# A change to a kernel

A Trainium2 kernel in raw Bass. Each change is traced through the code before it is run; then its result is given, and at the end why.

## The inputs

From the reference program:

~~~python
D_MODEL = 1024
BATCH = 1
SEQ = 1024
DEPTH = 1
MEM_LEN = 256
NORM_EPS = 1e-6
MLA_HEADS = 8
MLA_NOPE_DIM = 64
MLA_ROPE_DIM = 32
MLA_QK_DIM = MLA_NOPE_DIM + MLA_ROPE_DIM
MLA_V_DIM = 64
MLA_Q_RANK = 192
MLA_KV_RANK = 128
ROPE_BASE = 10000.0
Q_BLOCK = 128
HG_HEADS = 4
HG_KEY_DIM = 128
HG_VAL_DIM = 128
HG_CHUNK = 64
MLA_WIDTH = MLA_HEADS * MLA_V_DIM
HG_FWIDTH = HG_HEADS * HG_KEY_DIM
HG_WIDTH = HG_HEADS * HG_VAL_DIM
MIX_WIDTH = MLA_WIDTH + HG_WIDTH
IN_SIZES = (MLA_Q_RANK, MLA_KV_RANK, MLA_ROPE_DIM, HG_FWIDTH, HG_FWIDTH, HG_FWIDTH, HG_WIDTH, HG_WIDTH)
IN_WIDTH = sum(IN_SIZES)
X_HEADS = 4
X_HEAD_DIM = D_MODEL // X_HEADS
MOE_GROUPS = 8
MOE_PER_GROUP = 8
MOE_EXPERTS = MOE_GROUPS * MOE_PER_GROUP
MOE_TOP_K = 2
MOE_HIDDEN = 256
MOE_BLOCK = 128
_first_inputs = first_inputs
SSM_GROUP = 16
SSM_WIDTH = D_MODEL // 2
SSM_GROUPS = SSM_WIDTH // SSM_GROUP
SSM_STATE = 64
CONV_WIDTH = D_MODEL
CONV_K = 3
D_FF = 4 * D_MODEL
DT_MIN = 1e-3
DT_MAX = 1e-1
def setup_inputs(seed=0):
    out = dict(first_inputs(seed))
    for name, value in second_inputs(seed + 1).items():
        if name != "x":
            out[name + "_2"] = value
    return out
def setup_inputs(seed=0):
    import zlib
    import numpy as np
    out = dict(_drawn_inputs(seed))
    spreads = {}
    factors = {'norm_ffn': 8.0,
     'moe_w_group': 3.831,
     'moe_b_group': 8.0,
     'moe_w_expert': 4.103,
     'moe_b_expert': 8.0,
     'moe_w_gate': 3.809,
     'moe_w_up': 3.583,
     'moe_w_down': 3.585,
     'norm_mix_g_2': 59.373,
     'b_in_2': 59.419,
     'lam_re_2': 64.0,
     'lam_im_2': 64.0,
     'log_dt_2': 64.0,
     'ssm_b_re_2': 64.0,
     'ssm_b_im_2': 64.0,
     'ssm_c_re_2': 64.0,
     'ssm_c_im_2': 64.0,
     'ssm_d_2': 200.0,
     'w_glu_a_2': 3.276,
     'w_glu_b_2': 23.905,
     'conv_b_2': 200.0,
     'norm_mlp_g_2': 200.0,
     'norm_final_g_2': 22.885}
    for name, (base, spread) in spreads.items():
        noise = np.random.default_rng([zlib.crc32(name.encode()), seed]).standard_normal(out[name].shape)
        drawn = base * np.exp(spread * noise) if base else spread * noise
        out[name] = jnp.asarray(drawn.astype(out[name].dtype))
    for name, factor in factors.items():
        out[name] = (out[name] * factor).astype(out[name].dtype)
    return out
~~~

## The kernel

This version passes the check below. Parts that the changes do not touch are left out, as marked.

~~~python
import math
from contextlib import ExitStack
import numpy as np
import concourse.bass as bass
from concourse import mybir
P = 128
F32 = mybir.dt.float32
F32R = mybir.dt.float32r
BF16 = mybir.dt.bfloat16
I32 = mybir.dt.int32
ALU = mybir.AluOpType
ACT = mybir.ActivationFunctionType
AX = mybir.AxisListType.X
T = 1024
NT = T // P
D = 1024
KD = D // P
EPS = 1e-6
CH = 512
# ... lines 20 to 22 left out
HALF = ROPE // 2
ROPE_BASE = 10000.0
HH, HK = 4, 128
LEVELS = 7
# ... lines 27 to 29 left out
G, PG, E, EH = 8, 8, 64, 256
# ... lines 31 to 46 left out
    def __init__(self, eng, sem, tally):
        self.eng, self.sem, self.tally = eng, sem, tally
# ... lines 49 to 67 left out
    def hold_sem(self, name):
        return self.ctx.enter_context(self.nc.semaphore(name))
    def recycle(self, most=60):
        if len(self.live) > most:
            self.spent += self.live
            self.live = []
# ... lines 74 to 92 left out
    rows = a["x"][0].rearrange("(m p) d -> p m d", p=P)
    c.x_in = [c.hold_sem(f"x{m}_in") for m in range(NT)]
    c.gain_in = c.hold_sem("first_gain_in")
# ... lines 96 to 127 left out
def norm_transpose(c, name, src, dst, gain, tiles, keep=None):
# ... lines 129 to 131 left out
        junk = sbuf(ctx, nc, f"{name}_junk", [P, D])
        ssq = sbuf(ctx, nc, f"{name}_ssq", [P, tiles])
        rstd = sbuf(ctx, nc, f"{name}_rstd", [P, tiles])
        normed = sbuf(ctx, nc, f"{name}_normed", [P, 2, D])
        ps = psum(ctx, nc, f"{name}_ps", 4)
        squared, scale_ready, row_ready, turned, evacuated = [
            c.sem(f"{name}_{x}") for x in ("squared", "scale_ready", "row_ready", "turned", "evacuated")]
# ... lines 139 to 185 left out
def norm_split(c, name, src, dst, gain, tiles, room=None, loads=(), arrived=None, fetch=None,
               gain_in=None, ahead=None, first=None, stream=None, following=None, sums_of=None):
# ... lines 188 to 192 left out
    rows = lambda n: blocks[n][0][:, blocks[n][1]]
    part = lambda n, i: blocks[n][2][i][:, :, blocks[n][1] * P:(blocks[n][1] + 1) * P]
    with ExitStack() as ctx:
        ssq = sbuf(ctx, nc, f"{name}_ssq", [P, tiles])
        rstd = sbuf(ctx, nc, f"{name}_rstd", [P, tiles])
        if room is None:
            room = sbuf(ctx, nc, f"{name}_room", [P, 3 * D])[:]
        junk, normed = room[:, 2 * D:3 * D], room[:, 0:2 * D].rearrange("p (b d) -> p b d", b=2)
        ps = psum(ctx, nc, f"{name}_ps", 8)
        summed, rooted, inverted, row_ready, turned, high_ready, evacuated = [c.sem(f"{name}_{x}") for x in (
            "summed", "rooted", "inverted", "row_ready", "turned", "high_ready", "evacuated")]
# ... lines 204 to 207 left out
        sums = lambda m: ps[:, 2 * (m % 4):2 * (m % 4) + 2, :].rearrange("p b (k t) -> p (b k) t", t=P)
# ... lines 209 to 309 left out
    def __init__(self, w, rows, src, evacuate, engine, tokens=None, then=None, finish=None, after=0,
                 ready=None, tiles=None, places=None):
        self.tiles, self.places = tiles, places
        self.w, self.rows, self.evacuate, self.engine, self.then = w, rows, evacuate, engine, then
        self.src, self.nk, self.finish, self.after, self.ready = src, w.shape[1], finish, after, ready
        self.tokens = tokens or (lambda b: slice(b * P, (b + 1) * P))
class Stream:
    def __init__(self, c, ctx, name, kp=2, cuts=2, at=None):
        self.c, self.kp, self.cuts, self.started, self.precut = c, kp, cuts, 0, 0
        raw, cut = [P, 2, kp, CH], [P, cuts, 2, kp, CH]
# ... lines 320 to 328 left out
    def begin(self, sp, jobs):
        for s, (_, _, w) in enumerate(self.pieces(jobs)[:2]):
            self.load(sp, s, w)
        self.started = 2
# ... lines 333 to 335 left out
        raw, (high, _) = self.first_pieces(self.pieces(jobs)[0][2])
# ... lines 337 to 339 left out
        raw, (high, low) = self.first_pieces(self.pieces(jobs)[0][2])
        dve.wait_ge(ready, 1)
        self.c.nc.vector.tensor_tensor(low.bitcast(F32R), raw, high, ALU.subtract).then_inc(done, 1)
def project(c, name, stream, jobs, banks=8, source=None, source_at=0, side=None, following=None, fetch=None, tail=None,
            busy=(0, 0)):
# ... lines 345 to 347 left out
    n, started, before, precut = len(pieces), stream.started, list(c.arrivals), stream.precut
# ... lines 349 to 351 left out
    stream.started = stream.precut = 0
# ... lines 353 to 356 left out
        ps = psum(ctx, nc, f"{name}_ps", banks if side and side.banks else 8)
# ... lines 358 to 520 left out
        ps = psum(ctx, nc, f"{name}_ps", 8)
        turned, high_ready, emptied = [c.sem(f"{name}_{x}") for x in ("turned", "high_ready", "emptied")]
        sums = lambda n: ps[:, n % 8].rearrange("p (k t) -> p k t", t=P)
# ... lines 524 to 547 left out
        ps = psum(ctx, nc, f"{name}_ps", 8)
        turned = c.sem(f"{name}_turned")
        out = [c.sem(f"{name}_out{e}") for e in range(2)]
        def run(eng, copy, parity):
            for n in range(parity, len(items), 2):
                eng.wait_ge(turned, n + 1)
                evacuate(n, ps[:, n % 8], copy).then_inc(out[parity], 1)
# ... lines 555 to 587 left out
        scored, bias_ready, probs_ready, turned, mixed, stored = [
            c.sem(f"{name}_{x}") for x in
            ("scored", "bias_ready", "probs_ready", "turned", "mixed", "stored")]
# ... lines 591 to 692 left out
        scored, bias_ready, probs_ready, scaled, turned, mixed, stored = [
            c.sem(f"{name}_{x}") for x in
            ("scored", "bias_ready", "probs_ready", "scaled", "turned", "mixed", "stored")]
# ... lines 696 to 847 left out
def wide_norm(c, name, x, junk, ssq, width, gain, store=None):
# ... lines 849 to 916 left out
        ps = psum(ctx, nc, "hg_ps", 8)
# ... lines 918 to 921 left out
        merged, turned, copied, update, stepped, summed, evacuated = [per_slot(n) for n in (
            "merged", "turned", "copied", "update", "stepped", "summed", "evacuated")]
# ... lines 924 to 1110 left out
    banks, ps, piece = 0, None, 0
    def turn(self, steps, s, share):
        self.piece = 10 ** 6 if s is None else s
# ... lines 1114 to 1133 left out
    def __init__(self, c, name, x, dst, gain, gain_in, rows, junk, ssq, rstd):
        self.c, self.nc, self.x, self.dst, self.gain, self.gain_in = c, c.nc, x, dst, gain, gain_in
        self.rows, self.junk, self.ssq, self.rstd = rows, junk, ssq, rstd
        self.summed, self.rooted, self.inverted, self.row_ready, self.turned, self.high_ready, self.split = [
            c.hold_sem(f"{name}_rows_{n}") for n in (
                "summed", "rooted", "inverted", "row_ready", "turned", "high_ready", "split")]
    def row(self, m):
        return self.rows[m % len(self.rows)]
    def sums(self, m):
        ps, b = (self.tail_ps, 2 * m) if m < NT // 2 else (self.ps, 4 + 2 * (m % 2))
        return ps[:, b:b + 2].rearrange("p b (k t) -> p (b k) t", t=P)
    def part(self, m, i):
        return self.dst[i][:, :, m * P:(m + 1) * P]
    def root(self, act, m):
        self.nc.scalar.activation(self.junk, self.x[:, m].rearrange("p (a b) -> p a b", a=self.junk.shape[1]),
                                  ACT.Square, accum_out=self.ssq[:, m:m + 1]).then_inc(self.summed, 1)
        act.wait_ge(self.summed, m + 1)
        self.nc.scalar.activation(self.rstd[:, m:m + 1], self.ssq[:, m:m + 1], ACT.Sqrt, bias=self.c.eps[:, 0:1],
                                  scale=1.0 / D).then_inc(self.rooted, 1)
# ... lines 1153 to 1167 left out
    def high(self, act, m):
        act.wait_ge(self.turned, m + 1)
        self.nc.scalar.activation(self.part(m, 0).bitcast(F32R), self.sums(m), ACT.Copy).then_inc(self.high_ready, 1)
# ... lines 1171 to 1174 left out
    def beside_sums(self, act, added, before):
        for m in range(NT):
            act.wait_ge(added, before + m + 1)
            self.root(act, m)
            if m >= 5:
                self.high(act, m - 5)
        self.high(act, 3)
# ... lines 1182 to 1190 left out
    def turned_after(self, pe, added, before):
        for m in range(NT // 2):
            pe.wait_ge(added, before + 2 * m + 2)
            self.turn_row(pe, m)
    def last_stores(self, sp):
        pass
# ... lines 1197 to 1216 left out
        self.rstd, self.under = small[:, 0:2], small[:, 2]
        self.gain, self.other = gains
# ... lines 1219 to 1221 left out
        take = lambda i: room[:, i * half:(i + 1) * half].rearrange("p (m d) -> p m d", d=HALF)
        self.ang, self.t, self.tables = take(0), take(1), [take(2 + i) for i in range(4)]
        self.pos = room[:, 6 * half:6 * half + NT]
        self.junk = room[:, 7 * half:7 * half + QR + KVR + ROPE]
# ... lines 1226 to 1262 left out
        nc.scalar.activation(self.lb1, self.lb, ACT.Sigmoid, scale=-1.0).then_inc(self.bounded, 1)
# ... lines 1264 to 1318 left out
    at = [0]
    def take(n):
        at[0] += n
        return scratch[:, at[0] - n:at[0]]
# ... lines 1323 to 1341 left out
        turned, w_in, q_made, kv_made, tables_made = [c.sem(f"prep_{n}") for n in (
            "turned", "weights_in", "q_made", "kv_made", "tables_made")]
# ... lines 1344 to 1352 left out
        def bank(item, eng=None):
# ... lines 1354 to 1550 left out
def mix_first(c, a, x):
    nc = c.nc
    with ExitStack() as ctx:
        s = lambda n, shape, dt=F32: sbuf(ctx, nc, n, shape, dt)
        hT, high = twins(ctx, nc, "mix_hT", "mix_high", [P, KD, T])
# ... lines 1556 to 1565 left out
        lies = lambda n, shape, kb: nc.alloc_sbuf_tensor_at(n, shape, F32, offset=home + 1024 * kb)
        with ExitStack() as hg:
# ... lines 1568 to 1602 left out
            with low_:
                stream = Stream(c, low_, "mix_w", kp=1, cuts=3)
                low_.enter_context(nc.sbuf_tensor("mix_small", [P, (behind[0] - nc.sbuf_base) // 4], F32))
# ... lines 1606 to 1649 left out
            def fetch(sp):
                sp.dma_start(x[:], a["x"][0].rearrange("(m p) d -> p m d", p=P)).then_inc(back, 16)
                c.memory.fetch(sp)
# ... lines 1653 to 1656 left out
def add_jobs(c, src, w, x, back=None):
    nc = c.nc
    def add(i):
        at = slice(i * CH, (i + 1) * CH)
# ... lines 1661 to 1671 left out
        at = nc.sbuf_top - self.TOP
# ... lines 1673 to 1680 left out
        self.junk = nc.alloc_sbuf_tensor_at("x_mem_junk", [P, D], F32, offset=at - 4 * D)
        self.ssq = nc.alloc_sbuf_tensor_at("x_mem_ssq", [P, MEM // P], F32, offset=at - 4 * D - 32)
        self.rstd = nc.alloc_sbuf_tensor_at("x_mem_rstd", [P, MEM // P], F32, offset=at - 4 * D - 64)
        self.stream = Stream(c, None, "x_w", at=self.stream_at)
    def fetch(self, sp):
        a = self.a
        for t, src in ((self.mem[:], a["mem"][0].rearrange("(m p) d -> p m d", p=P)),
                       (self.gains[:, 0], a["norm_mem"].to_broadcast([P, D])),
                       (self.gains[:, 1], a["norm_cross"].to_broadcast([P, D]))):
            sp.dma_start(t, src).then_inc(self.fetched, 16)
class MemoryTurned(Side):
    def __init__(self, c, rows):
        self.c, self.nc, self.rows = c, c.nc, rows
        self.summed, self.rooted, self.inverted, self.row_ready, self.turned, self.high_ready, self.split = [
            c.sem(f"x_mem_{n}") for n in (
                "summed", "rooted", "inverted", "row_ready", "turned", "high_ready", "split")]
    def sums(self, m):
        return self.tail_ps[:, 2 * m:2 * m + 2].rearrange("p b (k t) -> p (b k) t", t=P)
# ... lines 1699 to 1732 left out
    def beside_sums(self, act, added, before):
        for m in range(MEM // P):
            act.wait_ge(self.turned, m + 1)
            self.nc.scalar.activation(self.part(m, 0).bitcast(F32R), self.sums(m), ACT.Copy).then_inc(
                self.high_ready, 1)
    def after_sum(self, dve, b):
        if b is None:
            for m in range(MEM // P):
                dve.wait_ge(self.high_ready, m + 1)
                self.nc.vector.tensor_tensor(self.part(m, 1).bitcast(F32R), self.sums(m), self.part(m, 0),
                                             ALU.subtract).then_inc(self.split, 1)
    def last_stores(self, sp):
        pass
# ... lines 1746 to 1759 left out
    def sums(self, m):
        return self.ps[:, 2 * (m % 3):2 * (m % 3) + 2].rearrange("p b (k t) -> p (b k) t", t=P)
# ... lines 1762 to 1798 left out
    def __init__(self, c, kv, q, ssq, q_ssq, squares, junk, gain, other):
        self.c, self.kv, self.q, self.ssq, self.q_ssq, self.gain, self.other = c, kv, q, ssq, q_ssq, gain, other
        self.squares, self.junk = squares, junk
        self.dve = self.act = None
        self.summed, self.rooted, self.q_summed = [c.hold_sem(f"x_k_{n}") for n in ("summed", "rooted", "q_summed")]
# ... lines 1804 to 2027 left out
        def fetch(sp):
            with nc.allow_non_contiguous_dma("small parameters"):
                for t, src in small:
                    sp.dma_start(t, src).then_inc(small_in, 16)
# ... lines 2032 to 2065 left out
    def beside_sums(self, act, added, before):
        for m in range(self.ROOTED):
            act.wait_ge(added, before + m + 1)
            self.root(act, m, self.rows[:, BUFS - 1])
    def after_sum(self, dve, b):
        if b in (2, 4):
            self.scale(dve, b // 2 - 1, self.rows[:, b // 2 - 1])
    def turned_after(self, pe, added, before):
        pass
    def gpsimd(self, pool):
        pass
    def last_stores(self, sp):
        with self.nc.allow_non_contiguous_dma("small parameters"):
            sp.dma_start(self.gain[:], self.a["norm_ffn"][0].rearrange("(p k) -> p k", p=P)).then_inc(
                self.gain_loaded, 16)
# ... lines 2081 to 2086 left out
def router(c, a, x, gain, w1, w2, slot_tok, slot_row, oend, weights, xn, early, following):
# ... lines 2088 to 2100 left out
    with ExitStack() as ctx:
# ... lines 2102 to 2116 left out
        prod, low, dst = [room[:, i * NT * E:(i + 1) * NT * E].rearrange("p (m e) -> p m e", e=E) for i in (0, 0, 1)]
# ... lines 2118 to 2124 left out
        both, ones, before = s("rt_both", [P, NT, E], BF16), s("rt_ones", [P, P], BF16), s("rt_before", [P, P], BF16)
# ... lines 2126 to 2129 left out
        loaded, turned, evacuated, made, taken, back, logits_ready = [
# ... lines 2131 to 2137 left out
        sums = lambda m: ps[:, 2 * (m % 2):2 * (m % 2) + 2, :].rearrange("p b (k t) -> p (b k) t", t=P)
# ... lines 2139 to 2141 left out
        def take(act, h):
            act.wait_ge(made, 4 * (h + 1))
            nc.scalar.activation(lgT[:, h * CH:(h + 1) * CH], ps_l[:NE, h], ACT.Copy).then_inc(taken, 1)
        blocks = following(base, list(c.live), (ps[:, 0:2], ps[:, 2:4], ps_b[:, 0:1], ps_l))
        with nc.Block() as block:
# ... lines 2147 to 2177 left out
            def _(act):
                def root(m):
                    if m >= BUF:
                        act.wait_ge(turned, m - BUF + 1)
                        act.wait_ge(kept[m % BUF], 16 * (m // BUF))
                    ahead_rows.root(act, m, row(m))
# ... lines 2184 to 2203 left out
                def scale(m):
                    ahead_rows.scale(dve, m, row(m))
# ... lines 2206 to 2365 left out
class Gathers:
    def __init__(self, c, name, sem, xn, slot_tok, depth, rows, itok):
        self.nc, self.xn, self.slot_tok, self.depth, self.rows, self.itok = c.nc, xn, slot_tok, depth, rows, itok
        self.gathered = [sem(f"{name}_gathered{b}") for b in range(depth)]
        self.cleared, self.indexed, self.gathers = [sem(f"{name}_{x}") for x in ("cleared", "indexed", "gathers")]
        self.rows_turned = None
    def gather(self, pool, n, b, column):
        nc, d = self.nc, self.depth
        if column is not None:
            source = self.slot_tok[:, bass.ds(column if isinstance(column, int) else pool.snap(column), 1)]
# ... lines 2376 to 2384 left out
class ExpertSteps:
    def __init__(self, c, ctx, name, a, xn, y, gain, slot_tok, slot_row, depth, small, parts, slots, weights, gathers, like=None, base=0, banks=None):
# ... lines 2387 to 2424 left out
    def scatter(self, pool, n, b, column, use):
        source = self.slot_row[:, bass.ds(column if isinstance(column, int) else pool.snap(column), 1)]
# ... lines 2427 to 2443 left out
    def up(self, pe, n, b, use):
# ... lines 2445 to 2515 left out
class ExpertBlocks:
    def __init__(self, c, a, xn, y, gain, slot_tok, slot_row, weights, gathers, oend, ov_expert, ov_count):
        self.c, self.nc, self.oend, self.ov_expert, self.ov_count = c, c.nc, oend, ov_expert, ov_count
        self.make = lambda base, banks: ExpertSteps(
            c, None, "moe", a, xn, y, gain, slot_tok, slot_row, BUFS, 1, 2, 3, weights, gathers, None, base, banks)
    def begin(self, base, routed, banks):
        self.routed = routed
        self.steps = self.make(base, banks)
        self.numbered = self.c.sem("moe_over_blocks_numbered")
        return self
# ... lines 2526 to 2582 left out
def moe_first(c, a, x):
    nc = c.nc
    xn = nc.dram_tensor("ffn_rows", [T, D], F32).ap()
# ... lines 2586 to 2648 left out
class ExpertSums:
    def __init__(self, c, x, places, residual, moved):
        self.c, self.nc, self.x, self.places, self.residual, self.moved = c, c.nc, x, places, residual, moved
        self.src = c.results.rearrange("(m p k) d -> p m k d", p=P, k=2)
        self.got = [c.sem(f"sum_rows{m}_in") for m in range(NT)]
        self.shared, self.first, self.added = [c.sem(f"sum_{n}") for n in ("shared", "first", "added")]
# ... lines 2655 to 2728 left out
class Spaces:
    def __init__(self, c, a, relaid, u, first, second, third, small, first_free):
# ... lines 2731 to 2745 left out
        take = lambda k: second[:, at + 16 * k:at + 16 * k + 16]
# ... lines 2747 to 2776 left out
    def fetch(self, sp):
        sp.wait_ge(self.c.relay, 16 * self.c.relays)
        sp.dma_start(self.craw.rearrange("p i t n -> p (i t n)"), self.relaid[:, S5_RAW:S5_RAW + 8 * P]).then_inc(self.craw_in, 16)
        sp.dma_start(self.raw, self.relaid[:, 0:S5_RAW]).then_inc(self.raw_in, 16)
# ... lines 2781 to 2799 left out
class Convolution(Side):
    def __init__(self, c, convolve, source, high, low):
        self.c, self.convolve, self.source, self.high, self.low = c, convolve, source, high, low
        self.high_ready, self.low_ready = c.hold_sem("conv_high_ready"), c.hold_sem("conv_low_ready")
        self.dve = self.act = None
# ... lines 2805 to 2830 left out
class Split(Side):
    def __init__(self, c, src, pair, first):
        self.c, self.src, self.pair, self.first = c, src, pair, first
        self.high_ready, self.low_ready = [c.hold_sem(f"m2_split_{n}") for n in (
            "high_ready", "low_ready")]
# ... lines 2836 to 2847 left out
class Gelu(Side):
    banks = 4
    def __init__(self, c, y, z, high, low):
        self.c, self.y, self.z, self.high, self.low = c, y, z, high, low
        self.dve = self.act = self.pe = None
        self.gelu_ready, self.made, self.high_ready = [c.hold_sem(f"z_{n}") for n in ("gelu_ready", "made", "high_ready")]
        self.took = c.hold_sem("z_taken")
# ... lines 2855 to 2868 left out
    def sums(self, n):
        return self.ps[:, n % 4].rearrange("p (k t) -> p k t", t=P)
# ... lines 2871 to 2914 left out
class Parameters(Side):
    def __init__(self, spaces):
        self.x = spaces
        self.dve = self.act = None
# ... lines 2919 to 3023 left out
class Recurrence(Side):
# ... lines 3025 to 3028 left out
    def __init__(self, spaces, parameters):
        self.x, self.parameters = spaces, parameters
        self.dve = self.act = self.pe = self.sp = None
        self.spent = 0.0
# ... lines 3033 to 3133 left out
    def scalar_steps(self, act):
        x, nc = self.x, self.x.nc
        def take(n, out, ps, ready):
            act.wait_ge(x.made, n + 1)
            nc.scalar.activation(out, ps, ACT.Copy).then_inc(ready, 1)
            act.wait_ge(ready, n % 8 + 1)
            act.sem_inc(x.took[n % 4], 1)
# ... lines 3141 to 3204 left out
    def vector_steps(self, dve):
# ... lines 3206 to 3212 left out
        dve.wait_ge(x.made, self.TURN_B + 8)
# ... lines 3214 to 3237 left out
        dve.wait_ge(x.made, self.TURN_U + 8)
# ... lines 3239 to 3243 left out
        for k in range(8):
# ... lines 3245 to 3247 left out
            dve.wait_ge(x.made, n + 1)
# ... lines 3249 to 3282 left out
        for k in range(8):
# ... lines 3284 to 3286 left out
            dve.wait_ge(x.made, n + 1)
# ... lines 3288 to 3291 left out
def mix_second(c, a, x):
# ... lines 3293 to 3296 left out
    with ExitStack() as ctx:
        s = lambda n, shape, dt=F32: sbuf(ctx, nc, n, shape, dt)
        base = nc.sbuf_base
        t1 = s("m2_t1", [P, KD, T])
        t2, t2_cut = twins(ctx, nc, "m2_t2", "m2_t2_cut", [P, KD, T])
        u, u_cut = twins(ctx, nc, "m2_u", "m2_u_cut", [P, SG, SJ, SC])
        residual = nc.dram_tensor("residual", [P, NT * D], F32).ap()
        gate = x[:].rearrange("p m d -> p (m d)").rearrange("p (k t) -> p k t", k=KD)
        c.recycle(0)
        moved = c.hold_sem("residual_moved")
        relaid = c.relaid
        with ExitStack() as early:
            s = lambda n, shape, dt=F32: sbuf(early, nc, n, shape, dt)
            high, glu = twins(early, nc, "m2_high", "m2_glu", [P, KD, T])
            pair = (high, s("m2_low", [P, KD, T]))
            stream = Stream(c, early, "m2_w")
# ... lines 3313 to 3340 left out
            input_job = [Job(columns(w_in[:, 0:SW], 0), True, pair, lambda b, ps: v.tensor_tensor(
# ... lines 3342 to 3363 left out
            def with_gate(j):
                def finish(b):
                    at = (slice(None), 4 * j + b // 2, half(b))
                    return v.tensor_tensor(glu[at], glu[at], gate[at], ALU.mult)
                return finish
            def mix_in(j):
                def evacuate(b, ps):
                    at = (slice(None), 4 * j + b // 2, half(b))
                    do(v.tensor_tensor(glu[at], ps, glu[at], ALU.mult))
                    return v.tensor_tensor(t1[at], t1[at], glu[at], ALU.add)
                return evacuate
# ... lines 3375 to 3381 stand in the diff
                     (laid[:].rearrange("p i k -> p (i k)"), relaid[:, S5_RAW + 8 * P:]),
                     (ubias[:].rearrange("p g c -> p (g c)"),
                      a["b_in_2"][0, 0:SW].unsqueeze(0).to_broadcast([P, SW]))]
            def keep_residual(sp):
                stream.begin(sp, input_job)
                s5.fetch(sp)
            places = [t.rearrange("p (k d) -> p k d", k=2) for part in (
                u[:].rearrange("p g j c -> p (g j c)"), room[:, 4 * D:8 * D]) for t in (
                part[:, 0:2 * D], part[:, 2 * D:4 * D])]
            norm_split(c, "m2_norm", x, pair, gain, NT, room[:, :3 * D], loads, fetch=keep_residual, ahead=s5,
                       stream=stream, following=input_job,
                       sums_of=ExpertSums(c, x, places, residual, moved))
            parameters = Parameters(s5)
# ... lines 3395 to 3409 stand in the diff
         (("22", False),), (("21", False),))
NEGATIVE = (3, 4, 5)
SUMS = (("S1", 0), ("S2", 0), ("S1", 1), ("S2", 1), ("S4", 0), ("S4", 1), ("S3", 0), ("S3", 1))
SUMS_AT = {1: SUMS[0:2], 2: SUMS[2:4], 3: SUMS[4:5], 4: SUMS[5:6], 6: SUMS[6:7], 7: SUMS[7:8]}
USES = {name: q for q, names in enumerate(PRODUCTS) for name in names[:2]}
FINAL = ("11", "12", "22", "21")
SLOTS = {"B11": (0, 1), "T1": (0, 2), "B21": (1, 1), "T2": (2, 3), "T4": (2, 4), "B22": (3, 1), "T3": (3, 2)}
# ... lines 3417 to 3428 stand in the diff
        self.a_high, self.a_low, self.w_high, self.w_low = [sem(n) for n in ("a_high", "a_low", "w_high", "w_low")]
        self.summed, self.products, self.added, self.copied, self.made = [sem(n) for n in (
            "summed", "products", "added", "copied", "made")]
        self.adds, self.copies = [], []
        adds = copies = 0
        for u, unit in enumerate(units):
            for q, takes in enumerate(TAKES):
                self.adds.append(adds)
# ... lines 3437 to 3440 left out
    def piece(self, g):
        return g // 14, g % 14 // 2, g % 2
    def at(self, u, q):
        return 7 * u + q
    def split(self, u, name, h):
# ... lines 3446 to 3448 left out
    def final_done(self, u, block, h):
        return 8 * sum(unit.up for unit in self.units[:u]) + 2 * FINAL.index(block) + h + 1
    def a_block(self, u, name, h):
        i, k = int(name[1]) - 1, int(name[2]) - 1
        return self.units[u].act[:, 4 * k + 2 * h:4 * k + 2 * h + 2, i * CH:(i + 1) * CH]
# ... lines 3454 to 3460 stand in the diff
        else:
            eng.wait_ge(self.more[slot][h], 16 * (MORE[slot] * u + times - 1))
    def a_part(self, g, i):
        return self.a_ring[:, g % RING, i]
    def w_part(self, g, i):
        return self.w_ring[:, g % RING, i]
    def c_block(self, u, block, tile):
        i, j = int(block[0]) - 1, int(block[1]) - 1
        if self.units[u].up:
            return self.units[u].dst[:, 4 * j + tile, i * CH:(i + 1) * CH]
        return self.units[u].dst[:, 4 * i + tile, j * CH:(j + 1) * CH]
    def block_of(self, u, name, h):
# ... lines 3473 to 3488 stand in the diff
        name = PRODUCTS[q][0]
        if g >= RING:
            act.wait_ge(self.products, 4 * (g - RING + 1))
        if name[0] == "A":
            self.act_ready(act, u, name, h)
# ... lines 3494 to 3498 left out
    def high_w(self, act, g):
        u, q, h = self.piece(g)
        name = PRODUCTS[q][1]
        if g >= RING:
            act.wait_ge(self.products, 4 * (g - RING + 1))
# ... lines 3504 to 3506 left out
    def low_a(self, dve, g):
# ... lines 3508 to 3513 left out
    def low_w(self, dve, g):
        u, q, h = self.piece(g)
        dve.wait_ge(self.w_high, g + 1)
        self.nc.vector.tensor_tensor(self.w_part(g, 1).bitcast(F32R), self.w_slot(PRODUCTS[q][1], h),
                                     self.w_part(g, 0), ALU.subtract).then_inc(self.w_low, 1)
    def sum(self, dve, u, name, h):
        nc, out = self.nc, self.a_sum(name, h)
        if name == "S1":
            self.act_ready(dve, u, "A22", h)
            self.act_ready(dve, u, "A21", h)
            if u:
                dve.wait_ge(self.a_low, self.split(u - 1, "S1", h))
            ins = nc.vector.tensor_tensor(out, self.a_block(u, "A22", h), self.a_block(u, "A21", h), ALU.subtract)
        elif name == "S2":
            if u:
                dve.wait_ge(self.a_low, self.split(u - 1, "S3", h))
# ... lines 3530 to 3532 left out
        elif name == "S4":
            dve.wait_ge(self.a_low, self.split(u, "S2", h))
            ins = nc.vector.scalar_tensor_tensor(out, self.a_block(u, "A12", h), -1.0, self.a_sum("S2", h),
                                                 ALU.mult, ALU.subtract)
        else:
            dve.wait_ge(self.a_low, self.split(u, "S4", h))
            ins = nc.vector.tensor_tensor(out, self.a_block(u, "A11", h), self.a_block(u, "A21", h), ALU.subtract)
        ins.then_inc(self.summed, 1)
    def take(self, eng, u, q, mine):
# ... lines 3542 to 3550 stand in the diff
                if mine == "scalar":
                    if len(TAKES[q]) > 1:
                        eng.wait_ge(self.added, adds + tile + 1)
                    nc.scalar.activation(at, ps, ACT.Copy, scale=-1.0 if q in NEGATIVE else 1.0).then_inc(
                        self.copied, 1)
                    continue
                if not first:
                    before = [n for n, t in enumerate(TAKES) if (block, True) in t][0]
                    if up:
                        eng.wait_ge(self.copied, self.copies[self.at(u, before)] + tile + 1)
                    else:
                        k = [b for b, f in TAKES[before]].index(block)
                        eng.wait_ge(self.added, self.adds[self.at(u, before)] + 4 * k + tile + 1)
                elif not up and u >= 2:
                    last = [n for n, t in enumerate(TAKES) if (block, False) in t][0]
                    eng.wait_ge(self.added, self.adds[self.at(u - 2, last)] + tile + 1)
                nc.vector.tensor_tensor(at, at, ps, ALU.subtract if q in NEGATIVE else ALU.add).then_inc(
                    self.added, 1)
    def square(self, dve, u, q):
        block = [b for b, first in TAKES[q] if not first][0]
        i, j = int(block[0]) - 1, int(block[1]) - 1
        for h in range(2):
            at = self.units[u].dst[:, 4 * j + 2 * h:4 * j + 2 * h + 2, i * CH:(i + 1) * CH]
            dve.wait_ge(self.added, self.adds[self.at(u, q)] + 2 * h + 2)
            self.nc.vector.scalar_tensor_tensor(at, at, 0.0, at, ALU.max, ALU.mult).then_inc(self.made, 1)
    def bank_free(self, pe, u, q, tile):
# ... lines 3577 to 3586 left out
        if n:
            pe.wait_ge(self.added, self.adds[self.at(u, q)] + 4 * (n - 1) + tile + 1)
# ... lines 3589 to 3601 left out
    def begin(self, sp):
        for name, slot in (("B22", 2), ("B11", 0), ("B21", 1)):
            for h in range(2):
                self.load(sp, 0, name, slot, h)
# ... lines 3606 to 3610 left out
    def run(self):
        c, nc, rows, final = self.c, self.nc, self.rows, self.final
        c.recycle()
        units, n = self.units, 14 * len(self.units)
        last = len(units) - 1
        with ExitStack() as ctx:
            self.ps = rows.ps = psum(ctx, nc, f"{self.name}_ps", 8)
            with nc.Block() as block:
                @block.sync
# ... lines 3620 to 3626 stand in the diff
                        for name, slot, was in (("B21", 1, "B21"), ("B11", 0, "T1"), ("B22", 3, "T3"), ("B22", 2, "T4")):
                            for h in range(2):
                                sp.wait_ge(self.w_low, self.split(u - 1, was, h))
                                self.load(sp, u, name, slot, h)
                    final.last_stores(sp, self.a_low, 14 * last)
                @block.gpsimd
                def _(pool):
                    c.clear()
                    for u in range(len(units)):
                        if u:
                            self.first_sums(pool, u)
                        for name, slot, was in (("B12", 0, "B11"), ("B21", 2, "T2"), ("B12", 3, "B22")):
                            for h in range(2):
                                pool.wait_ge(self.w_low, self.split(u, was, h))
# ... lines 3641 to 3743 stand in the diff
        self.gain, self.junk, self.ssq, self.rstd = gain, junk, ssq, rstd
        self.out = c.out[0].rearrange("(m p) d -> p m d", p=P)
        self.gain_in, self.summed, self.rooted, self.inverted, self.scaled = [c.sem(f"fin_{n}") for n in (
            "gain_in", "summed", "rooted", "inverted", "scaled")]
    def roots(self, act, tiles, added, before):
        nc, x, ssq, rstd = self.nc, self.x, self.ssq, self.rstd
        for m in tiles:
            act.wait_ge(added, before + m + 1)
            nc.scalar.activation(self.junk, x[:, m], ACT.Square, accum_out=ssq[:, m:m + 1]).then_inc(self.summed, 1)
# ... lines 3753 to 3755 left out
    def scale(self, dve, m):
        nc, x, rstd = self.nc, self.x, self.rstd
        if m == 0:
            dve.wait_ge(self.gain_in, 16)
# ... lines 3760 to 3764 left out
    def last_stores(self, sp, read, value):
# ... lines 3766 to 3779 left out
def program(nc, a, out, stages=("mix", "cross", "moe", "mix2")):
    with ExitStack() as ctx:
        c = Core(nc, ctx)
        c.out, c.stored = out, c.hold_sem("result_stored")
        c.relay = c.hold_sem("s5_parameters_laid_out")
        c.relaid = nc.dram_tensor("s5_laid_out", [P, S5_RAW + 8 * P + 9 * KD], F32).ap()
# ... lines 3786 to 3809 left out
~~~

## The check

Each version is built for the chip and then run in the instruction-level simulator with its race detector on. The run must end, and the outputs must be finite and agree with the reference within bounds. A version can fail by a data race, a semaphore race, a deadlock, NaN or inf, wrong values, a read of memory that it has not written, or a refusal by the build. The simulator fills memory that was never written with NaN and refuses most reads of bytes that still belong to an earlier tile.

## Change 1, to the kernel above

~~~diff
--- before.py
+++ after.py
@@ -3375,7 +3375,6 @@
             glu_jobs = [Job(columns(a["w_glu_b_2"][0], j), False, z_pair, gate_glu(j), "scalar",
                             finish=with_gate(j)) for j in range(2)]
             glu_jobs += [Job(columns(a["w_glu_a_2"][0], j), False, z_pair, mix_in(j), "vector") for j in range(2)]
-            out_jobs = add_jobs(c, pair, a["w_out_2"][0], x, (moved, 16 * NT + 16))
             room = t1[:].rearrange("p k t -> p (k t)")
             gain = room[:, 3 * D:4 * D]
             loads = [(gain, a["norm_mix_g_2"].to_broadcast([P, D])),
@@ -3395,15 +3394,11 @@
             project(c, "m2_u", stream, input_job, side=parameters, following=value_jobs, busy=(0, 9))
             project(c, "m2_cv", stream, value_jobs, banks=4, side=Recurrence(s5, parameters), following=gate_jobs)
             project(c, "m2_gates", stream, gate_jobs, side=conv, following=last_jobs)
+            c.recycle(0)
             project(c, "m2_last", stream, last_jobs, banks=4, side=Gelu(c, u[:], z, *z_pair), following=glu_jobs)
-            project(c, "m2_glu", stream, glu_jobs, side=Split(c, t1, pair, 6), following=out_jobs)
-            mlp_rows, begin_mlp = mlp_second(c, a, x, base)
-            def fetch_residual(sp):
-                sp.dma_start(x[:].rearrange("p m d -> p (m d)"), residual).then_inc(moved, 16)
-                begin_mlp(sp)
-            project(c, "m2_out", stream, out_jobs, source=t1, source_at=KD // 2, fetch=fetch_residual, tail=mlp_rows,
-                    busy=(0, 20))
-            mlp_rows.sevens.run()
+            sevens = out_and_mlp(c, a, x, t1, residual, moved, base)
+            project(c, "m2_glu", stream, glu_jobs, fetch=sevens.begin, tail=FirstPiece(sevens))
+            sevens.run()
 PRODUCTS = (("A11", "B11", 0, True), ("A12", "B21", 1, True), ("S2", "T2", 0, False), ("S4", "B22", 1, True),
             ("S1", "T1", 0, False), ("S3", "T3", 1, True), ("A22", "T4", 1, False))
 TAKES = ((("11", True),), (("11", False),), (("21", True),), (("12", True),), (("12", False), ("22", True)),
@@ -3417,12 +3412,12 @@
 MORE = (1, 0, 3, 1)
 RING = 3
 class Unit:
-    def __init__(self, act, w, dst, up):
-        self.act, self.w, self.dst, self.up = act, w, dst, up
+    def __init__(self, act, w, dst, up, made=None, back=None):
+        self.act, self.w, self.dst, self.up, self.made, self.back = act, w, dst, up, made, back
 class Sevens:
-    def __init__(self, c, name, units, raw, sums, a_ring, w_ring, rows, final):
+    def __init__(self, c, name, units, slots, sums, a_ring, w_ring, rows, final):
         self.c, self.nc, self.units, self.name, self.rows, self.final = c, c.nc, units, name, rows, final
-        self.raw, self.sums, self.a_ring, self.w_ring = raw, sums, a_ring, w_ring
+        self.slots, self.sums, self.a_ring, self.w_ring = slots, sums, a_ring, w_ring
         sem = lambda n: c.hold_sem(f"{name}_{n}")
         self.arrived = [[sem(f"slot{s}_half{h}_arrived") for h in range(2)] for s in range(4)]
         self.more = [[sem(f"slot{s}_half{h}_more") for h in range(2)] for s in range(4)]
@@ -3454,7 +3449,7 @@
     def a_sum(self, name, h):
         return self.sums[:, 0 if name == "S1" else 1, 2 * h:2 * h + 2]
     def w_slot(self, name, h):
-        return self.raw[:, SLOTS[name][0], 2 * h:2 * h + 2]
+        return self.slots[SLOTS[name][0]][:, 2 * h:2 * h + 2]
     def filled(self, eng, u, slot, h, times):
         if times == 1:
             eng.wait_ge(self.arrived[slot][h], 16 * (u + 1))
@@ -3473,16 +3468,16 @@
         i, k = int(name[2]) - 1, int(name[1]) - 1
         return self.units[u].w[:, 4 * k + 2 * h:4 * k + 2 * h + 2, i * CH:(i + 1) * CH]
     def load(self, sp, u, name, slot, h):
-        sp.dma_start(self.raw[:, slot, 2 * h:2 * h + 2], self.block_of(u, name, h)).then_inc(
+        sp.dma_start(self.slots[slot][:, 2 * h:2 * h + 2], self.block_of(u, name, h)).then_inc(
             self.arrived[slot][h], 16)
     def load_more(self, pool, u, name, slot, h):
-        pool.dma_start(self.raw[:, slot, 2 * h:2 * h + 2], self.block_of(u, name, h),
+        pool.dma_start(self.slots[slot][:, 2 * h:2 * h + 2], self.block_of(u, name, h),
                        accum_op=ALU.add).then_inc(self.more[slot][h], 16)
     def act_ready(self, eng, u, name, h):
-        if self.units[u].up:
-            if u == 0:
-                eng.wait_ge(self.rows.split, NT if name != "A11" and name != "A12" else NT // 2)
-        else:
+        made = self.units[u].made
+        if made == "rows":
+            eng.wait_ge(self.rows.split, NT if name not in ("A11", "A12") else NT // 2)
+        elif made == "hidden":
             eng.wait_ge(self.made, self.final_done(u - 1, name[1:], h))
     def high_a(self, act, g):
         u, q, h = self.piece(g)
@@ -3542,9 +3537,14 @@
         nc, up = self.nc, self.units[u].up
         adds, copies = self.adds[self.at(u, q)], self.copies[self.at(u, q)]
         g = 14 * u + 2 * q + 1
+        back = self.units[u].back
         for block, first in TAKES[q]:
             if (first and up) != (mine == "scalar"):
                 continue
+            if back and block in ("11", "21") and first:
+                eng.wait_ge(back[0], back[1] + 16 * int(block[0]))
+            if first and self.units[u].made == "rows" and block == "11":
+                eng.wait_ge(self.rows.turned, 6)
             for tile in range(4):
                 ps, at = self.ps[:, 4 * PRODUCTS[q][2] + tile], self.c_block(u, block, tile)
                 eng.wait_ge(self.products, 4 * g + tile + 1)
@@ -3620,7 +3620,7 @@
                 def _(sp):
                     for u in range(len(units)):
                         if u == 0:
-                            sp.wait_ge(rows.turned, NT)
+                            self.fetch(sp)
                             for h in range(2):
                                 self.load(sp, 0, "B22", 3, h)
                             continue
@@ -3641,103 +3641,127 @@
                                 self.load_more(pool, u, name, slot, h)
                 @block.scalar
                 def _(act):
+                    self.high_w(act, 1)
                     self.high_a(act, 1)
-                    self.high_w(act, 1)
                     for g in range(n):
+                        u, q, h = self.piece(g)
                         if g + 2 < n:
+                            self.high_w(act, g + 2)
+                            if g == 12:
+                                rows.high(act, 2)
+                                rows.high(act, 3)
                             self.high_a(act, g + 2)
-                            self.high_w(act, g + 2)
-                        for m in {0: (4, 5), 1: (6, 7)}.get(g, ()):
+                        if g == 10:
+                            for m in range(NT // 2):
+                                act.wait_ge(self.added, self.adds[self.at(0, 4)] + m + 1)
+                                rows.root(act, m)
+                        if g == 13:
+                            for m in range(NT // 2, NT):
+                                act.wait_ge(self.added, self.adds[self.at(0, 6)] + m - NT // 2 + 1)
+                                rows.root(act, m)
+                        for m in {11: (0, 1), 14: (4, 5), 15: (6, 7)}.get(g, ()):
                             rows.high(act, m)
-                        u, q, h = self.piece(g)
                         if h and units[u].up:
                             self.take(act, u, q, "scalar")
-                        if u == last and q == 4 and h:
+                        if u == last and q == 5 and h:
                             final.roots(act, range(NT // 2), self.added, self.adds[self.at(u, 4)])
                     final.roots(act, range(NT // 2, NT), self.added, self.adds[self.at(last, 6)] - NT // 2)
                 @block.vector
                 def _(dve):
-                    rows.scale(dve, 4)
+                    self.low_w(dve, 1)
                     self.low_a(dve, 1)
-                    self.low_w(dve, 1)
                     for g in range(n):
-                        if g == 0:
-                            rows.scale(dve, 5)
+                        u, q, h = self.piece(g)
+                        for m in {10: (0, 1), 11: (2,), 14: (4, 5)}.get(g, ()):
+                            rows.scale(dve, m)
+                        if g == 11:
+                            self.take(dve, u, q, "vector")
+                            rows.scale(dve, 3)
                         if g + 2 < n:
+                            self.low_w(dve, g + 2)
                             self.low_a(dve, g + 2)
-                            self.low_w(dve, g + 2)
-                        if g == 0:
+                        if g == 14:
                             rows.scale(dve, 6)
                             rows.scale(dve, 7)
-                        u, q, h = self.piece(g)
                         for name, half in SUMS_AT.get(2 * q + h, ()):
                             self.sum(dve, u, name, half)
-                        if h:
+                        if h and g != 11:
                             self.take(dve, u, q, "vector")
                             if units[u].up and any(not first for _, first in TAKES[q]):
                                 self.square(dve, u, q)
-                        if u == last and q == 5:
-                            for m in range(2 * h, 2 * h + 2):
+                        if u == last and q == 6 and h == 0:
+                            for m in range(NT // 2):
                                 final.scale(dve, m)
                     for m in range(NT // 2, NT):
                         final.scale(dve, m)
                 @block.tensor
                 def _(pe):
+                    turns = {(11, 1): 0, (11, 3): 1, (12, 1): 2, (12, 3): 3, (14, 1): 4, (14, 3): 5, (15, 1): 6, (15, 3): 7}
                     for g in range(n):
+                        pe.wait_ge(self.w_low, g + 1)
                         pe.wait_ge(self.a_low, g + 1)
-                        pe.wait_ge(self.w_low, g + 1)
-                        if g == 2:
+                        if g == 16:
                             pe.wait_ge(rows.split, NT)
                         for tile in range(4):
                             self.multiply(pe, g, tile)
-                            if tile in (1, 3) and g < 2:
-                                m = 4 + 2 * g + tile // 2
-                                if m >= 6:
+                            if (g, tile) in turns:
+                                m = turns[g, tile]
+                                if m >= 2:
                                     pe.wait_ge(rows.split, m - 1)
                                 rows.turn_row(pe, m)
 class RowsNormed(RowsTurned):
+    def sums(self, m):
+        b = 4 * (m // 4) + 2 * (m % 2)
+        return self.ps[:, b:b + 2].rearrange("p b (k t) -> p (b k) t", t=P)
     def high(self, act, m):
         act.wait_ge(self.turned, m + 1)
         self.nc.scalar.activation(self.dst[:, :, m * P:(m + 1) * P], self.sums(m), ACT.Copy).then_inc(self.split, 1)
+class FirstPiece:
+    def __init__(self, sevens):
+        self.sevens = sevens
     def gpsimd(self, pool):
         self.sevens.first_sums(pool, 0)
     def beside_sums(self, act, added, before):
         self.sevens.high_w(act, 0)
-        super().beside_sums(act, added, before)
+        act.wait_ge(added, before + 1)
         self.sevens.high_a(act, 0)
-    def after_sum(self, dve, b):
+    def after_sum(self, eng, b):
         if b is None:
-            self.scale(dve, 3)
-            self.sevens.low_w(dve, 0)
-            self.sevens.low_a(dve, 0)
-        elif 2 <= b < 5:
-            self.scale(dve, b - 2)
-def mlp_second(c, a, x, base):
+            self.sevens.low_w(eng, 0)
+            self.sevens.low_a(eng, 0)
+    def turned_after(self, pe, added, before):
+        pass
+    def last_stores(self, sp):
+        pass
+def out_and_mlp(c, a, x, t1, residual, moved, base):
     nc = c.nc
     lies = lambda n, shape, kb: nc.alloc_sbuf_tensor_at(n, shape, F32, offset=base + 1024 * kb)
-    normed, hidden = lies("mlp_normed", [P, KD, T], 0), lies("mlp_hidden", [P, KD, T], 96)
-    raw = lies("mlp_raw", [P, 5, 4, CH], 32)
-    w_ring, a_ring = lies("mlp_w_ring", [P, RING, 2, 2, CH], 72), lies("mlp_a_ring", [P, RING, 2, 2, CH], 144)
-    sums = lies("mlp_sums", [P, 2, 4, CH], 128)
-    spare = raw[:, 3:5].rearrange("p s k n -> p (s k n)")
-    gain, gain_in = spare[:, 3 * D:4 * D], c.hold_sem("mlp_gain_in")
+    hidden, normed = lies("mlp_hidden", [P, KD, T], 0), lies("mlp_normed", [P, KD, T], 72)
+    slots = [lies(f"mlp_raw{i}", [P, 4, CH], kb) for i, kb in enumerate((32, 40, 136, 64))]
+    w_ring, a_ring = lies("mlp_w_ring", [P, RING, 2, 2, CH], 112), lies("mlp_a_ring", [P, RING, 2, 2, CH], 144)
+    sums = lies("mlp_sums", [P, 2, 4, CH], 48)
+    staged = [lies(f"mlp_row{i}", [P, D], kb) for i, kb in enumerate((104, 108, 8))]
+    gain, gain_in = lies("mlp_gain", [P, D], 168), c.hold_sem("mlp_gain_in")
     small = nc.alloc_sbuf_tensor_at("mlp_small", [P, 4, NT], F32, offset=nc.sbuf_top - 16 * NT)
     ssq, rstd, fin_ssq, fin_rstd = [small[:, i] for i in range(4)]
     junk = normed[:, 4:8, 3 * T // 4:T]
-    rows = RowsNormed(c, "mlp", x, normed, gain, (gain_in, 16), [spare[:, i * D:(i + 1) * D] for i in range(3)],
-                      junk, ssq, rstd)
-    units = []
+    rows = RowsNormed(c, "mlp", x, normed, gain[:], (gain_in, 16), [t[:] for t in staged], junk, ssq, rstd)
+    units = [Unit(t1, a["w_out_2"][0].rearrange("(k p) n -> p k n", p=P), x, False, back=(moved, 16 * NT))]
     for j in range(DFF // T):
         at = slice(j * T, (j + 1) * T)
-        units += [Unit(normed, a["w_ff1_2"][0, :, at].rearrange("(k p) n -> p k n", p=P), hidden, True),
-                  Unit(hidden, a["w_ff2_2"][0, at].rearrange("(k p) n -> p k n", p=P), x, False)]
+        units += [Unit(normed, a["w_ff1_2"][0, :, at].rearrange("(k p) n -> p k n", p=P), hidden, True, "rows"),
+                  Unit(hidden, a["w_ff2_2"][0, at].rearrange("(k p) n -> p k n", p=P), x, False, "hidden")]
     room = normed[:].rearrange("p k t -> p (k t)")
     final = FinalNorm(c, a, x, room[:, 0:D], room[:, D:2 * D], fin_ssq, fin_rstd)
-    rows.sevens = Sevens(c, "mlp", units, raw, sums, a_ring, w_ring, rows, final)
-    def begin(sp):
-        sp.dma_start(gain, a["norm_mlp_g_2"].to_broadcast([P, D])).then_inc(gain_in, 16)
-        rows.sevens.begin(sp)
-    return rows, begin
+    sevens = Sevens(c, "mlp", units, slots, sums, a_ring, w_ring, rows, final)
+    back = residual.rearrange("p (m d) -> p m d", d=D)
+    def fetch(sp):
+        for i in range(2):
+            at = slice(i * NT // 2, (i + 1) * NT // 2)
+            sp.dma_start(x[:, at], back[:, at]).then_inc(moved, 16)
+        sp.dma_start(gain[:], a["norm_mlp_g_2"].to_broadcast([P, D])).then_inc(gain_in, 16)
+    sevens.fetch = fetch
+    return sevens
 class FinalNorm:
     def __init__(self, c, a, x, gain, junk, ssq, rstd):
         self.c, self.nc, self.a, self.x = c, c.nc, a, x
~~~

### Trace

1. The diff, hunk by hunk.
- `mix_second`: `out_jobs` is gone. `c.recycle(0)` stands before `m2_last`. The `m2_glu` project loses its `Split` side and takes `sevens.begin` and `FirstPiece` as fetch and tail. The `m2_out` project is removed.
- `Unit` gains `made` and `back`. `Sevens` takes a list `slots` for `raw`. `act_ready` goes by `made`.
- `take` gains waits on `back` (semaphore `moved`) and on `rows.turned`.
- `run`: sync calls `self.fetch(sp)` where it waited for `rows.turned`. Scalar, vector and tensor interleave the row norm around pieces 10 to 16.
- `RowsNormed.sums` moves banks. `FirstPiece` and `out_and_mlp` replace `mlp_second`, with new offsets from `base`. x returns in two DMAs on `moved`.

2. Offsets in KiB from `base`. hidden is 0 to 32; slots are 32, 40, 136 and 64, each 8 long; sums is 48 to 64; normed is 72 to 104; staged rows are 104, 108 and 8, each 4 long; w_ring is 112 to 136; a_ring is 144 to 168; gain is 168 to 172. The only overlap inside the set is staged row 2 at 8 to 12 inside hidden. `m2_t1` is allocated first at `base`, so hidden and that row also lie on t1, the activations of unit 0.

3. Does staged row 2 destroy t1 data still needed? Bytes 8 to 12 KiB are t1's k=2, used by A11 and A21. The last such reads are piece 1 and the sums S1, S2 and S3. S3 is formed on the vector engine at 2q+h = 6 and 7. Row 2 is written by `rows.scale(dve, 2)` at g=11, later, and the chain through `summed` and `a_high` lies between. Row 5 uses the same slot, and `hidden` is first written there by `take` of block 11 in unit 1. The line `eng.wait_ge(self.rows.turned, 6)` holds that until row 5 has been read.

4. Is anything live during `m2_glu` under the early writes? Those are slots 2, 0, 1 at 136, 32, 40, w_ring piece 0 at 112 and a_ring piece 0 at 144. `glu` lies in the `early` allocations. The places of `z_pair` and of the stream's two buffers are in left-out lines, so this stays undecided. `mix_in` for j=0 writes t1 k 0 to 3 and j=1 writes k 4 to 7. Piece 0 is A11 half 0, k 0 and 1, hence made by job j=0. `high_a` after `act.wait_ge(added, before + 1)` reads finished data if `before` counts up to the last job, as the tail interface suggests.

5. Rows through PSUM. `sums`: m=0 and 2 use banks 0,1; m=1 and 3 use 2,3; m=4 and 6 use 4,5; m=5 and 7 use 6,7. Pieces 10 to 13 of unit 0 are q=5 and q=6, both in banks 4 to 7. Banks 0 to 3 last held q=4, taken by the vector engine at g=9, and row 0 is scaled at g=10 after it. So turn 0 at (11,1) meets free banks. Row 2 reuses 0,1 after `rows.split` reaches 1. Piece 14 writes banks 0 to 3; its A11 operand passes `act_ready` with `split` at 4, and PE waits `a_low` 15, so rows 0 to 3 are evacuated. Rows 4 and 5 at g=14 use 4 to 7, free after the take at g=13, which precedes `scale(4)` on the vector engine. Piece 16 waits for `split` at NT.

6. Can the interleaving block? Scalar g=10 issues high pieces 12, then roots 0 to 3 wait for `adds(0,4)+m+1`, met by the vector take at g=9. Vector g=10 scales rows 0 and 1; g=11 scales 2, takes q=5, then scales 3, whose slot needs row 0 turned at (11,1). Scalar g=12 waits rows 2 and 3 turned at PE g=12, whose pieces were split at loop g=10. Scalar g=13 roots 4 to 7 wait for the take at g=13, which needs PE piece 13, split at g=11. Vector g=14 scales 4 and 5, splits 16, then scales 6 and 7 after turns 3 and 4. Scalar g=15 evacuates 6 and 7, and vector S1 at g=15 waits for `split` 8. No cycle appears.

7. `c.recycle(0)` before `m2_last`: does it retire a semaphore still used? `conv_`, `z_`, `moved` and the sevens' names are from `hold_sem`. The `fin_` ones come from `c.sem`, made after this line, and the recycle shortens `live` before `run` calls `c.recycle()` with its limit of 60. It appears to protect them; what `c.arrivals` holds is left out.

8. The removed `sp.wait_ge(rows.turned, NT)`: formerly the last slots held staged rows. Now slot 3 is at 64 to 72, apart from staged rows, so the wait is not needed for that.

9. The return of x. `fetch` issues, for i=0 and 1, `sp.dma_start(x[:, at], back[:, at]).then_inc(moved, 16)`, with no wait between them. `moved` starts at 16*8 = 128 from the residual stores. `back=(moved, 16 * NT)`, and `take` does `eng.wait_ge(back[0], back[1] + 16 * int(block[0]))`: 144 for block 11, 160 for block 21. Block 11 then adds into x tiles 0 to 3, the first DMA's target; block 21 into tiles 4 to 7.

10. Does 144 mean the first DMA has landed? Both are in flight and both raise `moved` toward 160. The Trainium skill's page on DMA says that completion is not FIFO per issuing engine, and that two DMAs in flight sharing one semaphore let a wait pass on the later one's increments. So 8 counts from the first and 8 from the second, or 16 from the second alone, satisfy 144.

11. Does another line order them? Sync next issues gain and slot loads, with no wait on `moved`. In unit 0 the vector engine's wait for 144 comes at q=0, and the wait for 160 only at q=2. No other consumer of x intervenes. The removed code fetched x in one DMA and waited for 16 * NT + 16, the full total, so the fault is new. Elsewhere partial arrivals have their own semaphores (`x{m}_in`, `got`, `arrived[slot][h]`). The two halves of a slot also go to separate semaphores.

12. The wait for 160 is sound, since it is the total. The wait for 144 is one that different increments can meet, and on an unlucky order the add would touch x while the first half still arrives. The structure is present on every schedule, in the first take of unit 0. The aliasing in step 4 remains unproven. The forecast is a semaphore race on `moved`.

Verdict before the run: it fails with a semaphore race (chance of passing: 22 in 100).

### Result

The version failed with a semaphore race.

~~~text
SemaphoreRace: DVE (I-18990) waits for semaphore $229 residual_moved >= 144, which can be met by SP (I-17675) (incremented it to 144) and also by SP (I-17676) (incremented it to 160): on hardware the wait may pass after either.
~~~

## Trying a fix

Steps 9 to 12 found this: SP's I-17675 and I-17676 are the two x loads in `fetch`, raising `residual_moved` to 144 and 160, and DVE's I-18990 is the wait for 144 before block 11. The second half needs its own semaphore.

~~~diff
--- before.py
+++ after.py
@@ -3543,5 +3543,5 @@
                 continue
             if back and block in ("11", "21") and first:
-                eng.wait_ge(back[0], back[1] + 16 * int(block[0]))
+                eng.wait_ge(*back[int(block[0]) - 1])
             if first and self.units[u].made == "rows" and block == "11":
                 eng.wait_ge(self.rows.turned, 6)
@@ -3747,5 +3747,7 @@
     junk = normed[:, 4:8, 3 * T // 4:T]
     rows = RowsNormed(c, "mlp", x, normed, gain[:], (gain_in, 16), [t[:] for t in staged], junk, ssq, rstd)
-    units = [Unit(t1, a["w_out_2"][0].rearrange("(k p) n -> p k n", p=P), x, False, back=(moved, 16 * NT))]
+    landed = [moved, c.hold_sem("residual_second_half_in")]
+    units = [Unit(t1, a["w_out_2"][0].rearrange("(k p) n -> p k n", p=P), x, False,
+                  back=((moved, 16 * NT + 16), (landed[1], 16)))]
     for j in range(DFF // T):
         at = slice(j * T, (j + 1) * T)
@@ -3759,5 +3761,5 @@
         for i in range(2):
             at = slice(i * NT // 2, (i + 1) * NT // 2)
-            sp.dma_start(x[:, at], back[:, at]).then_inc(moved, 16)
+            sp.dma_start(x[:, at], back[:, at]).then_inc(landed[i], 16)
         sp.dma_start(gain[:], a["norm_mlp_g_2"].to_broadcast([P, D])).then_inc(gain_in, 16)
     sevens.fetch = fetch
~~~

Only the first load now raises `moved` from 128 to 144, and the second raises its own semaphore to 16, so each wait counts the one load that fills its x tiles. The patch holds one more semaphore, while the removed `Split` side gave two back. A second fault behind this one is the larger risk, since the later units have not been shown clean; the row norm's order, recounted, shows none. Chance of passing: 77 in 100.

The patched version passed the check.

The run confirms that with a semaphore for each half the check passes; the patched version was not run on a chip. The patch cures the fault: each total now needs the load that fills its own x tiles. It adds no order between the loads and keeps the two-part return, at the price of one more semaphore. That the residual stores bring `moved` to 128 rests on left-out lines.

## Why change 1 failed

A wait for at least a count of DMA increments is safe from an uncounted increment only if that increment is ordered after the wait or after the increments counted. The second load was ordered after neither: by the Trainium skill's DMA page, completion is not FIFO per issuing engine. On a chip the add could work on tiles still landing. Before the change, one load and a wait for the full total protected the adds into `x`.

The trace in hindsight. The forecast was right, and steps 9 and 10 decided it. Step 11 is false in "No other consumer of x intervenes": between the two waits `take` at q=1 also updates block 11 of x, since `TAKES[1]` is `(("11", False),)`. That leaves the finding untouched. Steps 4 and 7 rested on left-out lines (`z_pair`, the tail interface, `c.arrivals`). The patched version leaves the layout, the bank plan and the interleaving of steps 2 to 8 unchanged and passed, so those doubts close for the simulator, not for a chip.

To carry over. When several DMAs raise one semaphore, as when one load is split, check every wait below the total: counts from a later DMA in flight can meet it. Each DMA then needs its own semaphore, or a wait for the total, or an order that puts the later DMA's increments after the wait or after the increments that the wait counts.
